# A change to a kernel

A Trainium2 kernel in raw Bass. Each change is traced through the code before it is run; then its result is given, and at the end why.

## The inputs

From the reference program:

~~~python
D_MODEL = 1024
BATCH = 1
SEQ = 256
DEPTH = 2
DEC_BATCH = 8
DEC_SEQ = 8
PAST_LEN = 2048
PAGE_SIZE = 128
N_A_LAYERS = DEPTH // 2
N_B_LAYERS = DEPTH - N_A_LAYERS
D_FF = 2816
CONV_W = 31
N_HEADS = 16
HEAD_DIM = D_MODEL // N_HEADS
N_KV = 4
GROUP = N_HEADS // N_KV
CMP_STRIDE = 16
L_CMP = 2 * CMP_STRIDE
CMP_HID = 128
SEL_BLK = 64
N_SELECT = 16
WINDOW = 512
W_BLK = 128
N_BAND = WINDOW // W_BLK + 1
SEL_QBLK = 16
N_KV_ROWS = 6
N_PAGED = 4
EPS = 1e-6
NEG = -1e30
FORCE = 1e9
F32 = jnp.float32
kernel_name = 'yoco_conformer_conv_nsa_step'
_drawn_inputs = setup_inputs
def setup_inputs(seed: int = 0) -> dict:
    key = jax.random.key(seed)
    ks = jax.random.split(key, 32)
    n_pages = PAST_LEN // PAGE_SIZE
    n_pool = (5 * DEC_BATCH * n_pages) // 4
    wbuf = min(WINDOW, PAST_LEN)
    def nrm(i, shape, scale=1.0):
        return jax.random.normal(ks[i], shape, F32) * scale
    page_table = jax.random.permutation(ks[3], n_pool)[:DEC_BATCH * n_pages]
    page_table = page_table.reshape(DEC_BATCH, n_pages).astype(jnp.int32)
    return {
        'x_prompt': nrm(0, (BATCH, SEQ, D_MODEL)),
        'x_sample': nrm(1, (DEC_BATCH, DEC_SEQ, D_MODEL)),
        'cache_kv': nrm(2, (n_pool, PAGE_SIZE, N_PAGED, N_KV, HEAD_DIM)),
        'page_table': page_table,
        'state_kv_win': nrm(4, (DEC_BATCH, wbuf, N_KV_ROWS - N_PAGED, N_KV, HEAD_DIM)),
        'state_conv': nrm(5, (N_A_LAYERS, DEC_BATCH, CONV_W - 1, D_MODEL), 0.5),
        'norm_g': 1.0 + nrm(6, (DEPTH, 3, D_MODEL), 0.02),
        'w_ff_in': nrm(7, (DEPTH, 2, D_MODEL, 2 * D_FF), D_MODEL ** -0.5),
        'w_ff_out': nrm(8, (DEPTH, 2, D_FF, D_MODEL), D_FF ** -0.5),
        'w_pw1': nrm(9, (N_A_LAYERS, D_MODEL, 2 * D_MODEL), D_MODEL ** -0.5),
        'w_dw': nrm(10, (N_A_LAYERS, CONV_W, D_MODEL), CONV_W ** -0.5),
        'b_dw': nrm(11, (N_A_LAYERS, D_MODEL), 0.01),
        'ln_g': 1.0 + nrm(12, (N_A_LAYERS, D_MODEL), 0.02),
        'ln_b': nrm(13, (N_A_LAYERS, D_MODEL), 0.01),
        'w_pw2': nrm(14, (N_A_LAYERS, D_MODEL, D_MODEL), D_MODEL ** -0.5),
        'g_kv': 1.0 + nrm(15, (D_MODEL,), 0.02),
        'w_kv': nrm(16, (D_MODEL, N_KV_ROWS * N_KV * HEAD_DIM), D_MODEL ** -0.5),
        'w_cmp1': nrm(17, (2, L_CMP, HEAD_DIM, CMP_HID), (L_CMP * HEAD_DIM) ** -0.5),
        'b_cmp1': nrm(18, (2, CMP_HID), 0.01),
        'w_cmp2': nrm(19, (2, CMP_HID, HEAD_DIM), CMP_HID ** -0.5),
        'b_cmp2': nrm(20, (2, HEAD_DIM), 0.01),
        'pe_cmp': nrm(21, (2, L_CMP, HEAD_DIM), 0.1),
        'w_qg': nrm(22, (N_B_LAYERS, D_MODEL, N_HEADS * HEAD_DIM + 3 * N_HEADS), D_MODEL ** -0.5),
        'w_o': nrm(23, (N_B_LAYERS, N_HEADS * HEAD_DIM, D_MODEL), (N_HEADS * HEAD_DIM) ** -0.5),
        'g_final': 1.0 + nrm(24, (D_MODEL,), 0.02),
    }
def setup_inputs(seed=0):
    import zlib
    import numpy as np
    out = dict(_drawn_inputs(seed))
    spreads = {}
    factors = {'b_dw': 4.247,
     'ln_g': 4.234,
     'ln_b': 8.0,
     'g_kv': 8.276,
     'b_cmp1': 59.328,
     'b_cmp2': 35.039,
     'g_final': 8.031,
     'pe_cmp': 6.192}
    for name, (base, spread) in spreads.items():
        noise = np.random.default_rng([zlib.crc32(name.encode()), seed]).standard_normal(out[name].shape)
        drawn = base * np.exp(spread * noise) if base else spread * noise
        out[name] = __import__('jax').numpy.asarray(drawn.astype(out[name].dtype))
    for name, factor in factors.items():
        out[name] = (out[name] * factor).astype(out[name].dtype)
    return out
~~~

## The kernel

This version passes the check below. Parts that the changes do not touch are left out, as marked.

~~~python
from contextlib import ExitStack
import numpy as np
import concourse.bass as bass
from concourse import mybir
from concourse.alu_op_type import AluOpType as ALU
ACT = mybir.ActivationFunctionType
F32 = mybir.dt.float32
F32R = mybir.dt.float32r
I32 = mybir.dt.int32
AX_X = mybir.AxisListType.X
P = 128
D = 1024
KT = D // P
SEQ = 256
NB = 8
NQ = 8
TS = NB * NQ
T = SEQ + TS
FF = 2816
FT = FF // P
TAPS = 31
# ... lines 22 to 30 left out
CS = 16
NCH = PAST // CS
NCP = SEQ // CS
# ... lines 34 to 48 left out
V_B1, V_B2, V_PE, V_ROWS = 88, 90, 91, 123
S_SEL, S_NEW, S_WIN, S_WNEW, S_CMP = 0, PAST, PAST + TS, PAST + TS + WIN, PAST + 2 * TS + WIN
S_COLS = S_CMP + P
CREDIT = 2
# ... lines 53 to 96 left out
class Phase:
    def __init__(self, n, dmas, cols, before):
        self.n, self.dmas, self.cols = n, dmas, cols
        self.base = before.end if before else 0
        self.loaded0 = before.loaded0 + 16 * before.dmas * before.n // 2 if before else 0
        self.end = self.base + n
    def upto(self, i, u, ahead=0):
        return i * 2 + (self.base + 2 * ahead + u + 1)
    def loaded(self, i, ahead=0):
        return i * (16 * self.dmas) + (self.loaded0 + 16 * self.dmas * (ahead + 1))
def slab_phases():
    up, down = (FT, 2, 2 * D), (2 * KT, 1, FT // 2 * P)
    wide = 2 * D
# ... lines 110 to 112 left out
    phases, last = {}, None
    for name, shape in order:
        last = phases[name] = Phase(*shape, last)
    return phases
class Seen:
    def __init__(self):
        self.n = {}
    def __getitem__(self, sem):
        return self.n.get(sem.name, 0)
    def add(self, sem, k=1):
        self.n[sem.name] = self[sem] + k
        return self[sem]
    def wait(self, eng, sem, k=1):
        eng.wait_ge(sem, self.add(sem, k))
def program(nc, ins, outs, where):
    with ExitStack() as ctx:
        def sb(name, *shape, dt=F32):
            return ctx.enter_context(nc.sbuf_tensor(name, list(shape), dt))
# ... lines 131 to 134 left out
        def sem(name):
            return ctx.enter_context(nc.semaphore(name))
        const = sb("const", P, where["sel_bias"][0])
        xT = sb("xT", P, KT, T)
        W = sb("W", P, 2, 2 * D)
        SF, SR = both("S", 8 * D)
        HF, HR = both("H", 2 * KT * T)
        GF, GR = both("G", 14968)
# ... lines 143 to 148 left out
        kT = sb("kT", P, 2, 2, T)
        w2 = sb("w2", P, 2, HD)
# ... lines 151 to 158 stand in the diff
        cst, cst_part = sb("cst", P, 2), sb("cst_part", P, 2)
        eps = sb("eps", P, 1)
        warm = sb("warm", P, 1)
        stat = sb("stat", P, 3, T)
        tmp = sb("tmp", P, 4, T)
        ptab = sb("ptab", P, NB, dt=I32)
        ptabf = sb("ptabf", P, NB)
        ptrow = sb("ptrow", 1, P, dt=I32)
# ... lines 167 to 174 left out
        PSA = ctx.enter_context(nc.psum_tensor("PSA", [P, 8, 512], F32))
        PS = [PSA[:, i, :] for i in range(8)]
# ... lines 177 to 179 left out
        ident, meanm = cn("ident"), cn("mean")
# ... lines 181 to 183 left out
        def area(a, at, *shape):
            n = int(np.prod(shape))
            names = "abcd"[:len(shape)]
            return a[:, at:at + n].rearrange(f"p ({' '.join(names)}) -> p {' '.join(names)}",
                                             **dict(zip(names, shape))) if len(shape) > 1 else a[:, at:at + n]
# ... lines 189 to 200 left out
        RAW, HI, LO = range(3)
        hR = [area(HR, p * KT * T, KT, T) for p in range(2)]
# ... lines 203 to 209 stand in the diff
        rowsf = rows[:, :, :, :].rearrange("p t c d -> p (t c d)")
        convS = rowsf[0:TS, 0:D]
        convP = rowsf[0:HIST, D:2 * D]
        hist = rowsf[0:120, 0:2 * D].rearrange("p (h d) -> p h d", h=2)
        vr = rowsf[:, 2 * D:2 * D + 3 * P]
        STG = [area(GF, 4720 + u * 4096, 8, 512) for u in range(2)]
# ... lines 216 to 222 stand in the diff
        pages = [area(GF, u * 4096, NPAGE, 256) for u in range(2)]
        kpg, vpg = pages
        STGp = [area(GF, u * 4096, 8, 512) for u in range(2)]
        qT = area(GF, 8192, KT, T)
        w1p = area(GF, 8192 + KT * T, 2, 16, P)
# ... lines 228 to 231 left out
        S = area(SF, 4096, S_COLS)
# ... lines 233 to 237 left out
        SP_ = area(SF, 4104, 4, 528)
        PTp = area(SF, 4104 + 4 * 528, 2, 5, P)
# ... lines 240 to 248 stand in the diff
            win_stored attn_in
            kt_turned kt_out0 kt_out1 s_scores s_biased c_max c_exp c_scaled imp_sum imp_sumout imp_ready
# ... lines 251 to 254 left out
        gathered = [sem("gathered0"), sem("gathered1")]
# ... lines 256 to 258 left out
        win_used = [sem("win_used0"), sem("win_used1")]
# ... lines 260 to 264 left out
        def load_pages(eng, b, c, page, used, loaded):
            eng.wait_ge(used, b + 1)
            eng.sem_inc(m["passed"], 1)
            for k in range(NPAGE):
                n = eng.value_load(ptrow[0:1, bass.ds(b * NPAGE + k, 1)], min_val=0, max_val=NPOOL - 1)
# ... lines 270 to 278 stand in the diff
            def ffn_up(layer, j):
                wi = ins["w_ff_in"][layer, j].rearrange("(k p) (h n) -> p k h n", p=P, h=2)
# ... lines 281 to 294 left out
            first, rest = slice(0, 2 * P), slice(2 * P, const.shape[1])
# ... lines 296 to 336 left out
            slabs("pw1", pw1)
            sp.wait_ge(m["lo_ready"], PH["pw1"].end + CREDIT)
# ... lines 339 to 350 stand in the diff
            wq = ins["w_qg"][0].rearrange("(k p) n -> p k n", p=P)
            def queries(i, u):
# ... lines 353 to 370 left out
            def load_keys(i, off):
                b, u = i * 2 + off, off % 2
                load_pages(sp, b, 2, kpg, K_used, K_loaded)
                sp.wait_ge(win_used[u], i + (off // 2 + 1))
                sp.sem_inc(m["passed"], 1)
                sp.dma_start(W[:, u, :], ins["state_kv_win"].rearrange("b (p r) c g d -> b p (r c g d)", r=WR)
                             [bass.ds(b, 1)].rearrange("a p c -> p (a c)")).then_inc(win_loaded[u], 16)
            load_keys(0, 0)
            with sp.Fori(0, NB // 2 - 1) as i:
# ... lines 380 to 393 stand in the diff
            pool.memset(eps[:, :], EPS).then_inc(m["pool_step"], 1)
            pool.memset(ones[:, :], 1.0).then_inc(m["pool_step"], 1)
            pool.memset(HF[:, 0:1], 0.0).then_inc(m["pool_step"], 1)
            pool.wait_ge(m["idx_ready"], 1)
            pool.wait_ge(m["evac_done"], OUTS_DOWN00 + CREDIT)
# ... lines 399 to 405 left out
                    pool.sem_inc(m["passed"], 1)
# ... lines 407 to 441 left out
        def pe_program(pe):
            seen = Seen()
# ... lines 444 to 446 left out
            def product(out, w, x, start, stop):
                pe.matmul(out, w[0], x[0], start=start, stop=False)
                pe.matmul(out, w[0], x[1], start=False, stop=False)
                return pe.matmul(out, w[1], x[0], start=False, stop=stop)
            def slabs(name, work, own_outs=True, first=None):
                ph, o = PH[name], outs_[0]
                def pair_of_slabs(i, first=None):
                    for u in range(2):
                        pe.wait_ge(m["lo_ready"], ph.upto(i, u) + CREDIT)
                        if own_outs:
                            pe.wait_ge(m["evac_done"], i * 2 + (o + u + 1))
                        work(i, u, first if u == 0 else None).then_inc(m["slab_used"], 1)
                pair_of_slabs(0, first)
                with pe.Fori(1, ph.n // 2) as i:
                    pair_of_slabs(i)
                outs_[0] += ph.n
# ... lines 463 to 478 left out
            def down(name):
                ph, o = PH[name], outs_[0]
# ... lines 481 to 497 left out
            def kv(i, u, first):
                for t, (at, n) in enumerate(TOK_TILES):
                    out = PS[2 * u][:, t * 256:t * 256 + 256] if t < 2 else PS[2 * u + 1][0:n, 0:256]
                    for k in range(KT):
                        if first and t == 0:
                            first(k)
# ... lines 504 to 512 stand in the diff
            def ffn(name, steps):
                if steps:
                    channel_mean((m["x_step"], steps))
# ... lines 516 to 545 stand in the diff
                    n = self.n
                    pe.wait_ge(m["gelu_ready"], b * 2 + 1)
# ... lines 548 to 552 left out
                    pe.wait_ge(m["gelu_ready"], b * 2 + 2)
                    for g in range(NKV):
                        out = PS[1][0:n, g * HD:g * HD + HD]
# ... lines 556 to 576 stand in the diff
            pe.wait_ge(m["consts_loaded"], 16)
            pe.wait_ge(m["x_loaded"], 32)
# ... lines 579 to 603 left out
            pe.wait_ge(m["vnew_ready"], 1)
            for k in range(KT):
                b, c = k // 4, (k % 4) * P
                pe.transpose(PS[b][0:TS, c:c + P], vnew[:, k, :], ident)
# ... lines 608 to 628 stand in the diff
            slabs("kv", kv, first=rows_in())
            pe.wait_ge(m["evac_done"], outs_[0] + CREDIT)
# ... lines 631 to 651 left out
            pe.matmul(PS[7][:, 0:3 * TS], cn("head_rows", NH), gsig[:, :], start=True, stop=True) \
# ... lines 653 to 660 stand in the diff
            for q in range(2):
                def unit(z, back, w):
                    return z * 4 + (16 * q + w + 1 - 4 * back)
                def scores(z, w):
# ... lines 665 to 671 left out
                    X, Y = PS[2 * (w % 2)], PS[2 * (w % 2) + 1]
# ... lines 673 to 727 left out
                pe.sem_inc(m["passed"], 1)
# ... lines 729 to 811 left out
            seen.wait(pe, m["h_ready"], 1)
            for g in range(6):
                t, h = g // 2, g % 2
                at, n = TOK_TILES[t]
                for k in range(4):
                    mm = pe.transpose(PS[g][0:n, k * P:k * P + P], oT[:, 4 * h + k, at:at + n], ident)
                mm.then_inc(m["y_turned"], 1)
        def act_program(act):
            seen = Seen()
            def warm_up(func):
                act.activation(warm[:, :], eps[:, :], func)
            def split(ph, i, u, ahead=0):
                act.wait_ge(slab_loaded[u], ph.loaded(i, ahead))
                act.wait_ge(m["slab_used"], ph.upto(i, u, ahead))
                act.activation(flat_slab[u][HI][:, 0:ph.cols], flat_slab[u][RAW][:, 0:ph.cols], ACT.Copy) \
                    .then_inc(m["hi_ready"], 1)
            def slabs(name, after, work=None):
                ph = PH[name]
                with act.Fori(0, ph.n // 2 - 1) as i:
                    for u in range(2):
                        if work:
                            work(i, u)
                        split(ph, i, u, 1)
                for u in range(2):
                    if work:
                        work(ph.n // 2 - 1, u)
                    if after:
                        split(PH[after], 0, u)
# ... lines 840 to 850 left out
            def rows_hi():
                for k in range(KT):
                    seen.wait(act, m["h_raw"])
                    act.activation(hR[0][:, k, :], tmp[:, k % 4, :], ACT.Copy).then_inc(m["h_hi"], 1)
            def ffn(name, after):
                rows_hi()
# ... lines 857 to 864 stand in the diff
                        self.loaded(b, t // 8)
# ... lines 866 to 881 stand in the diff
                        act.activation(hgel[:, c, 0:4 * self.n], PS[(7, 4)[c]][:, 0:4 * self.n], ACT.Gelu_apprx_tanh,
                                       bias=cst[:, c:c + 1]).then_inc(m["gelu_ready"], 1)
                def results(self, b):
                    n = self.n
                    act.wait_ge(m["kv_ready"], b * 2 + 1)
                    act.activation(self.kout(b), PS[0][:, 0:2 * n].rearrange("p (q n) -> p q n", q=2), ACT.Identity,
                                   bias=vecs[:, V_B2:V_B2 + 1]).then_inc(m["kv_out"], 1)
                    act.wait_ge(m["kv_ready"], b * 2 + 2)
# ... lines 890 to 900 stand in the diff
                            self.relay(after, t - 14)
                        if t in (6, 14):
                            act.wait_ge(m["rl_ready"], b * 16 + (8 + 8 * (t // 14)))
                            act.sem_inc(half_used[t // 14], 1)
                        if t == 1 and last is not None:
                            self.gelus(last)
# ... lines 907 to 913 stand in the diff
            for u in range(2):
                act.sem_inc(half_used[u], CREDIT_H)
            for k in range(KT):
                act.wait_ge(m["turned"], k + 1)
                act.activation(xT[:, k, :], PS[k][:, 0:T], ACT.Copy).then_inc(m["turned_out"], 1)
# ... lines 919 to 940 left out
            act.wait_ge(m["conv_turned"], 1)
            for h in range(2):
                act.activation(convS[:, 512 * h:512 * h + 512], PS[h][0:TS, :], ACT.Copy).then_inc(m["conv_rows"], 1)
                act.activation(convP[:, 512 * h:512 * h + 512], PS[2 + h][0:HIST, :], ACT.Copy) \
                    .then_inc(m["conv_rows"], 1)
            act.wait_ge(m["misc_loaded"], 16 * 7)
            act.activation(wgh[:, :, :], wg[:, :, :], ACT.Copy).then_inc(m["wg_hi"], 1)
# ... lines 948 to 966 stand in the diff
            cached.relay(0, 1)
            cached.batch(0, after=1)
# ... lines 969 to 983 stand in the diff
            for k in range(KT):
                if k < KT - 1:
# ... lines 986 to 991 stand in the diff
            root()
            rows_hi()
            slabs("kv", "up10")
            for i in range(4):
                act.wait_ge(m["kT_turned"], i + 1)
                act.activation(kT[:, i // 2, i % 2, :], PS[4 + i][:, 0:T], ACT.Copy).then_inc(m["kT_out"], 1)
# ... lines 998 to 1002 left out
            act.activation(gateP[:, :, :], PS[5][:, 0:96].rearrange("p (t n) -> p t n", t=2), ACT.Sigmoid) \
# ... lines 1004 to 1013 stand in the diff
            prompt.batch(NB)
            prompt.end(NB)
# ... lines 1016 to 1076 left out
            def batch_out(b):
                act.wait_ge(m["o_ready"], b + 1)
                act.activation(osb, PS[7][:, 0:256], ACT.Copy).then_inc(m["o_copied"], 1)
            batch_scores(0, None)
            with act.Fori(0, NB - 1) as b:
                batch_scores(b + 1, b)
# ... lines 1083 to 1095 stand in the diff
            root()
        def dve_program(dve):
            seen = Seen()
            steps = [0, 0]
            def did(ins):
                steps[1] += 1
                return ins.then_inc(m["dve_step"], 1)
            def settle():
                dve.wait_ge(m["dve_step"], steps[0] + steps[1])
            def low(u, upto, cols):
                dve.wait_ge(m["hi_ready"], upto)
                raw, hi, lo = [x[:, 0:cols] for x in flat_slab[u]]
                dve.tensor_tensor(lo, raw, hi, ALU.subtract).then_inc(m["lo_ready"], 1)
            def slabs(name, after, work):
                ph = PH[name]
                def one(i, u, nxt, ahead):
                    dve.wait_ge(m["slab_used"], ph.upto(i, u) + CREDIT)
                    work(i, u)
                    if nxt:
                        low(u, nxt.upto(i if ahead else 0, u, ahead), nxt.cols)
                with dve.Fori(0, ph.n // 2 - 1) as i:
                    for u in range(2):
                        one(i, u, ph, 1)
                for u in range(2):
                    one(ph.n // 2 - 1, u, PH[after] if after else None, 0)
                outs_[0] += ph.n
# ... lines 1122 to 1124 left out
                dve.tensor_tensor(tmp[:, 2 + slot, :], x, x, ALU.mult).then_inc(m["x_step"], 1)
                dve.wait_ge(m["x_step"], step + 1)
                dve.tensor_tensor(stat[:, 0, :], stat[:, 0, :], tmp[:, 2 + slot, :], ALU.add).then_inc(m["x_step"], 1)
            def down(name, after):
                ph, o, x0 = PH[name], outs_[0], x_steps[0]
                def tile(i, u, last=False):
# ... lines 1131 to 1133 left out
                    split = not last or after
# ... lines 1135 to 1138 left out
                    dve.scalar_tensor_tensor(x, PS[2 * u][:, 0:T], 0.5, x, ALU.mult, ALU.add).then_inc(m["evac_done"], 1)
# ... lines 1140 to 1156 left out
                    dve.tensor_tensor(t, PS[2 * u + 1][:, 0:T], tmp[:, u, :], ALU.mult).then_inc(m["gate_step"], 1)
                    dve.wait_ge(m["gate_step"], i * 4 + (g0 + 2 * u + 1))
                    dve.tensor_copy(hi, t).then_inc(m["gate_step"], 1)
                    dve.wait_ge(m["gate_step"], i * 4 + (g0 + 2 * u + 2))
                    dve.tensor_tensor(lo, t, hi, ALU.subtract).then_inc(m["evac_done"], 1)
# ... lines 1162 to 1168 left out
                    dve.tensor_tensor(x, PSA[:, 2 * u:2 * u + 2, 0:T], x, ALU.add).then_inc(m["evac_done"], 1)
# ... lines 1170 to 1180 left out
            def rows_lo(k, src):
                seen.wait(dve, m["h_hi"])
                dve.tensor_tensor(hR[1][:, k, :], src, hR[0][:, k, :], ALU.subtract).then_inc(m["h_ready"], 1)
# ... lines 1184 to 1234 left out
                dve.memset(x[:, :, :, 4 * P:4 * P + 2].bitcast(F32), 0.0)
            dve.wait_ge(m["evac_done"], outs_[0] + CREDIT)
# ... lines 1237 to 1247 stand in the diff
                        lambda tap: fullS[:, k, :, bass.ds(tap, NQ)])
            for k in range(KT):
                o1, i1, o2, i2 = conv_tiles(k)
# ... lines 1251 to 1283 stand in the diff
            dve.wait_ge(m["conv_stored"], 16 * (NB + 1))
            ffn("01", V_NORM + 16, "kv")
# ... lines 1286 to 1297 left out
            def queries(i, u):
                dve.tensor_scalar(qT[:, bass.ds(i * 4 + 2 * u, 2), :], PSA[:, 2 * u:2 * u + 2, 0:T], QSCALE, None,
                                  ALU.mult).then_inc(m["evac_done"], 1)
# ... lines 1301 to 1310 stand in the diff
            settle()
            dve.tensor_reduce(gateS[:, :, :], gm, AX_X, ALU.add).then_inc(m["gate_out"], 1)
            dve.wait_ge(m["kv_out"], 2 * (NB + 1))
# ... lines 1314 to 1396 left out
            def batch_scores(b):
# ... lines 1398 to 1435 left out
                def chunk(c):
                    dve.wait_ge(m["s_scores"], b * 6 + (c + 1))
                    at = 512 * (c - 1)
                    dst, bias = (S[:, at:at + 512], selb[:, at:at + 512]) if c < 5 else \
# ... lines 1440 to 1445 left out
                dve.sem_inc(m["passed"], 1)
                did(dve.max(out=top8[:, 0, :], in_=imp[:, 0, :]))
                settle()
                dve.sem_inc(m["passed"], 1)
# ... lines 1450 to 1452 left out
                dve.sem_inc(m["passed"], 1)
                did(dve.max(out=top8[:, 1, :], in_=imp[:, 1, :]))
                settle()
                dve.sem_inc(m["passed"], 1)
# ... lines 1457 to 1481 left out
            def batch_out(b):
                dve.wait_ge(m["o_turned"], b + 1)
                ob = PS[4][:, 256:512]
                for q in range(2):
                    for g in range(2):
# ... lines 1487 to 1490 left out
                        if q:
                            s.then_inc(m["o_out"], 1)
            batch_scores(0)
# ... lines 1494 to 1507 stand in the diff
            root()
            for k in range(KT):
# ... lines 1510 to 1536 left out
def kernel(**inputs):
# ... lines 1538 to 1541 left out
    arrays, ins = {}, {}
    for name, a in {**inputs, "const": table}.items():
        a = np.ascontiguousarray(a)
        arrays[f"in_{name}"] = a
        ins[name] = nc.dram_tensor(f"in_{name}", a.shape, mybir.dt.from_np(a.dtype), kind="ExternalInput").ap()
# ... lines 1547 to 1550 left out
~~~

## The check

Each version is built for the chip and then run in the instruction-level simulator with its race detector on. The run must end, and the outputs must be finite and agree with the reference within bounds. A version can fail by a data race, a semaphore race, a deadlock, NaN or inf, wrong values, a read of memory that it has not written, or a refusal by the build. The simulator fills memory that was never written with NaN and refuses most reads of bytes that still belong to an earlier tile.

## Change 1, to the kernel above

~~~diff
--- before.py
+++ after.py
@@ -151,8 +151,6 @@
         b2v = sb("b2v", 1, 256)
         ones = sb("ones", 1, P)
         wg = sb("wg", P, KT, 48)
-        neg_ident = sb("neg_ident", P, P, dt=F32R)
-        pes = sb("pes", P, 32, 2, dt=F32R)
         wgh, wgl = sb("wgh", P, KT, 48, dt=F32R), sb("wgl", P, KT, 48, dt=F32R)
         vecs = sb("vecs", P, V_ROWS)
         wdw = sb("wdw", P, TAPS * KT)
@@ -203,7 +201,6 @@
         gR = [area(GR, p * FT * T, FT, T) for p in range(2)]
         oT = area(HF, KT * T, KT, T)
         csum = oT
-        sq = area(HF, 0, KT, T)
         xin = area(GF, 0, 3, D)
         full = area(GF, 0, KT, FULL_W)
         fullS = full[:, :, PROMPT_W:].rearrange("p k (b r) -> p k b r", b=NB)
@@ -216,7 +213,7 @@
         w1 = W[:, :, :].rearrange("p c (j h) -> p c j h", h=P)
         w1s = [area(SR, part * 4096, 2, 16, P) for part in range(2)]
         RTs = area(HR, 0, 2, 2, 514), area(GR, 12912, 2, 2, 514)
-        RTp = area(HR, 0, 2, 2, 66), area(HR, KT * T, 2, 2, 66)
+        RTp = area(HF, 0, 2, 2, 66)
         hgel = area(W[:, 1, :], 0, 2, 512)
         RL = area(W[:, 1, :], 1024, 2, 512)
         vnew = stat[:, :, :].rearrange("p a t -> p (a t)")[:, 0:KT * TS].rearrange("p (k t) -> p k t", k=KT)
@@ -240,9 +237,9 @@
         qsl = area(SF, 4104 + 4 * 528 + 1280, 2, 256)
         yout = area(SF, 0, 3, D)
         PH = slab_phases()
-        names = """hi_ready lo_ready x_step gate_step h_raw h_hi w1_loaded w1p_loaded w1_high w1_low rt_high rt_low wg_hi cst_ready passed kv_stored conv_stored consts_loaded vecs_loaded x_loaded misc_loaded hist_loaded slab_used evac_done act_glu
+        names = """hi_ready lo_ready x_step gate_step h_raw h_hi w1_loaded w1p_loaded w1_high w1_low rt_high wg_hi cst_ready passed kv_stored conv_stored consts_loaded vecs_loaded x_loaded misc_loaded hist_loaded slab_used evac_done act_glu
             turned turned_out sq_ready ssum_ready mean_ready std_ready rstd_ready h_ready setup_done
-            conv_step conv_init hist_out cen_ready idx_ready slot_ready rt_turned rt_ready rl_ready vnew_ready z_ready gelu_ready
+            conv_step ln_step hist_out cen_ready idx_ready slot_ready rt_turned rt_ready rl_ready vnew_ready z_ready gelu_ready
             kv_ready kv_out conv_turned conv_rows stored kT_turned kT_out prow_loaded q_ready
             gate_logits gate_sig gate_spread gate_out gate_mul dve_step
             qsl_ready p_scores p_biased p_max p_exp p_scaled p_turned p_PT p_out o_evac oP_turned oP_out
@@ -270,9 +267,14 @@
                 src = cache[bass.ds(n, 1), :, c, :, :].rearrange("a t g d -> t (a g d)")
                 eng.dma_start(page[:, k, :], src).then_inc(loaded, 16)
         def sp_program(sp):
-            def slabs(name, load):
+            def slabs(name, load, first=None):
                 ph = PH[name]
-                with sp.Fori(0, ph.n // 2) as i:
+                if first:
+                    for u in range(2):
+                        for sem_, n in first[u]:
+                            sp.wait_ge(sem_, n)
+                        load(0, u)
+                with sp.Fori(1 if first else 0, ph.n // 2) as i:
                     for u in range(2):
                         sp.wait_ge(m["lo_ready"], ph.upto(i, u))
                         load(i, u)
@@ -339,12 +341,12 @@
             for c in range(2):
                 sp.dma_start(w1[:, c, :, :], ins["w_cmp1"][c].rearrange("(j s) d h -> (s d) j h", s=2)) \
                   .then_inc(m["w1_loaded"], 16)
-            sp.wait_ge(m["kv_out"], 2 * NB)
             def wide(src):
                 def load(i, u):
                     sp.dma_start(W256[u][RAW], src[:, :, bass.ds(i * 512 + u * 256, 256)]).then_inc(slab_loaded[u], 16)
                 return load
-            slabs("pw2", wide(ins["w_pw2"][0].rearrange("(k p) n -> p k n", p=P)))
+            slabs("pw2", wide(ins["w_pw2"][0].rearrange("(k p) n -> p k n", p=P)),
+                  first=[[(m["w1_low"], 2), (m["cst_ready"], 2)], [(m["kv_out"], 2 * NB)]])
             ffn(0, 1)
             slabs("kv", wide(ins["w_kv"].rearrange("(k p) n -> p k n", p=P)))
             ffn(1, 0)
@@ -380,14 +382,13 @@
                 for u in range(2):
                     load_keys(i, u + 1)
             load_keys(NB // 2 - 1, 1)
-            sp.wait_ge(m["o_out"], 2 * NB)
             wo = ins["w_o"][0].rearrange("(q g z d) n -> q g d z n", q=2, g=2, z=NZ)
             def out_proj(i, u):
                 for q in range(2):
                     for g in range(2):
                         sp.dma_start(W256[u][RAW][g * HD:g * HD + HD, q * NZ:q * NZ + NZ, :],
                                      wo[q, g, :, :, bass.ds(i * 512 + u * 256, 256)]).then_inc(slab_loaded[u], 16)
-            slabs("o", out_proj)
+            slabs("o", out_proj, first=[[(win_used[u], 1 + NB // 2)] for u in range(2)])
             ffn(1, 1)
         CREDIT_H = 1
         def pool_program(pool):
@@ -504,9 +505,9 @@
                         mm = product(out, [x[:, k, at:at + n] for x in hR], [W256[u][p][:, k, :] for p in (HI, LO)],
                                      k == 0, k == KT - 1)
                 return mm
-            def channel_mean(ready):
+            def channel_mean(ready, bank=4):
                 seen.wait(pe, *ready)
-                pe.matmul(PS[4][:, 0:T], meanm, stat[:, 0, :], start=True, stop=True).then_inc(m["mean_ready"], 1)
+                pe.matmul(PS[bank][:, 0:T], meanm, stat[:, 0, :], start=True, stop=True).then_inc(m["mean_ready"], 1)
             def rows_in():
                 n = seen.add(m["h_ready"], KT) - KT
                 return lambda k: pe.wait_ge(m["h_ready"], n + k + 1)
@@ -516,30 +517,27 @@
                 slabs("up" + name, gated, first=rows_in())
                 down("down" + name)
             class Compression:
-                def __init__(self, n, RT):
-                    self.n, self.RT = n, RT
+                def __init__(self, n, layer):
+                    self.n, self.layer = n, layer
                 def turn(self, b, t):
                     n, c = self.n, t % 2
                     pe.wait_ge(m["rt_ready"], b * 16 + (t + 1))
                     pe.wait_ge(m["rl_ready"], b * 16 + (t + 1))
                     for g in range(NKV):
-                        tr = pe.matmul(PS[5 + c][:, g * n:g * n + n], RL[0:n, c, g * P:g * P + P], ident[0:n, 0:n],
-                                       start=g == 0, stop=g == 3, is_transpose=True)
+                        tr = pe.transpose(PS[5 + c][:, g * n:g * n + n], RL[0:n, c, g * P:g * P + P], ident[0:n, 0:n])
                     tr.then_inc(m["rt_turned"], 1)
-                def low_part(self, b, t):
-                    n, j, c = self.n, t // 2, t % 2
-                    pe.wait_ge(m["rt_high"], b * 16 + (t + 1))
-                    pe.matmul(PS[5 + c][:, 0:4 * n], neg_ident[:, :], self.RT[0][:, j % 2, c, 0:4 * n], start=False,
-                              stop=True, skip_group_check=True).then_inc(m["rt_low"], 1)
                 def first_layer(self, b, t):
                     n, j, c = self.n, t // 2, t % 2
                     pe.wait_ge(m["rt_ready"], b * 16 + (t + 1 + CREDIT))
-                    if t < 2 and not (isinstance(b, int) and b == 0):
-                        pe.wait_ge(m["gelu_ready"], b * 2 + (c - 1))
+                    if t < 2:
+                        if isinstance(b, int) and b == 0:
+                            pe.wait_ge(m["w1_low"], c + 1)
+                        else:
+                            pe.wait_ge(m["gelu_ready"], b * 2 + (c - 1))
                     z = PS[(7, 4)[c]][:, 0:4 * n]
                     for h in range(2):
-                        mm = product(z, [w[:, c, 8 * h + j, :] for w in w1s],
-                                     [x[:, j % 2, c, h:4 * n + h] for x in self.RT], t < 2 and h == 0, j == 7 and h == 1)
+                        mm = self.layer(z, c, 8 * h + j, lambda x: x[:, j % 2, c, h:4 * n + h], t < 2 and h == 0,
+                                        j == 7 and h == 1)
                     if t >= 14:
                         mm.then_inc(m["z_ready"], 1)
                 def second_layer(self, b):
@@ -556,21 +554,18 @@
                         pe.matmul(out, ones[0:1, 0:n], b2v[0:1, g * HD:g * HD + HD], start=True, stop=False)
                         mm = pe.matmul(out, hgel[:, 1, g * n:g * n + n], w2[:, 1, :], start=False, stop=True)
                     mm.then_inc(m["kv_ready"], 1)
-                def batch(self, b, last=None):
+                def batch(self, b, last=None, at12=None):
                     for t in range(16):
                         self.turn(b, t)
-                        if t:
-                            self.low_part(b, t - 1)
-                        elif last is not None:
-                            self.low_part(last, 15)
                         if t > 1:
                             self.first_layer(b, t - 2)
                         elif last is not None:
                             self.first_layer(last, 14 + t)
                         if t == 4 and last is not None:
                             self.second_layer(last)
+                        if t == 12 and at12:
+                            at12()
                 def end(self, b):
-                    self.low_part(b, 15)
                     self.first_layer(b, 14)
                     self.first_layer(b, 15)
                     self.second_layer(b)
@@ -608,21 +603,22 @@
                 mm = pe.transpose(PS[2 + b][0:HIST, c:c + P], full[:, k, PROMPT_W - HIST:PROMPT_W], ident)
             mm.then_inc(m["conv_turned"], 1)
             pe.wait_ge(m["conv_rows"], 4)
-            pe.wait_ge(m["w1_low"], 1)
-            pe.wait_ge(m["misc_loaded"], 16 * 7)
+            pe.wait_ge(m["w1_loaded"], 32)
             for c in range(2):
                 for j in range(16):
-                    for part in range(2):
-                        mm = pe.matmul(PS[3][:, 2 * c:2 * c + 2], w1s[part][:, c, j, :], pes[:, 16 * c + j, :],
-                                       start=j == 0 and part == 0, stop=j == 15 and part == 1)
+                    mm = pe.matmul(PS[3][:, c:c + 1], w1[:, c, j, :], vecs[:, V_PE + 16 * c + j:V_PE + 16 * c + j + 1],
+                                   start=j == 0, stop=j == 15)
             mm.then_inc(m["turned"], 1)
-            cached = Compression(P, RTs)
+            pe.wait_ge(m["cst_ready"], 2)
+            pe.wait_ge(m["misc_loaded"], 16 * 7)
+            cached = Compression(P, lambda z, c, j, rows_, start, stop: product(
+                z, [w[:, c, j, :] for w in w1s], [rows_(x) for x in RTs], start, stop))
             cached.batch(0)
-            with pe.Fori(0, NB - 1) as b:
+            with pe.Fori(0, NB - 2) as b:
                 cached.batch(b + 1, b)
+            cached.batch(NB - 1, NB - 2, lambda: channel_mean((m["ssum_ready"], 1), 3))
             cached.end(NB - 1)
-            channel_mean((m["ssum_ready"], 1))
-            channel_mean((m["ssum_ready"], 1))
+            channel_mean((m["ln_step"], KT))
             slabs("pw2", pair, first=rows_in())
             ffn("01", SQ)
             channel_mean((m["x_step"], SQ))
@@ -653,8 +649,9 @@
                 .then_inc(m["gate_spread"], 1)
             pe.wait_ge(m["evac_done"], outs_[0] + CREDIT)
             pe.wait_ge(m["gate_out"], 1)
-            pe.wait_ge(m["w1_low"], 2)
-            prompt = Compression(NCP, RTp)
+            pe.wait_ge(m["w1p_loaded"], 32)
+            prompt = Compression(NCP, lambda z, c, j, rows_, start, stop: pe.matmul(
+                z, w1p[:, c, j, :], rows_(RTp), start=start, stop=stop))
             prompt.batch(NB)
             prompt.end(NB)
             pe.wait_ge(m["kv_out"], 2 * (NB + 1))
@@ -857,8 +854,9 @@
                 glu("up" + name, "down" + name, 0, ACT.Silu)
                 slabs("down" + name, after)
             class Compression:
-                def __init__(self, n, RT, halves, loaded, kout, vout):
-                    self.n, self.RT, self.halves, self.loaded, self.kout, self.vout = n, RT, halves, loaded, kout, vout
+                def __init__(self, n, RT, out_sem, halves, loaded, kout, vout):
+                    self.n, self.RT, self.out_sem, self.halves, self.loaded = n, RT, out_sem, halves, loaded
+                    self.kout, self.vout = kout, vout
                 def relay(self, b, t):
                     n, j, c = self.n, t // 2, t % 2
                     if t % 8 == 0:
@@ -866,16 +864,11 @@
                     src = self.halves[j // 4][0:n, 2 * (j % 4):2 * (j % 4) + 2, c * 256:c * 256 + 256]
                     act.activation(RL[0:n, c, :].rearrange("p (g s d) -> p s g d", g=NKV, s=2),
                                    src.rearrange("p s (g d) -> p s g d", g=NKV), ACT.Copy).then_inc(m["rl_ready"], 1)
-                def high_part(self, b, t):
+                def turned_out(self, b, t):
                     n, j, c = self.n, t // 2, t % 2
                     act.wait_ge(m["rt_turned"], b * 16 + (t + 1))
-                    act.activation(self.RT[0][:, j % 2, c, 0:4 * n], PS[5 + c][:, 0:4 * n], ACT.Copy) \
-                        .then_inc(m["rt_high"], 1)
-                def low_part(self, b, t):
-                    n, j, c = self.n, t // 2, t % 2
-                    act.wait_ge(m["rt_low"], b * 16 + (t + 1))
-                    act.activation(self.RT[1][:, j % 2, c, 0:4 * n], PS[5 + c][:, 0:4 * n], ACT.Copy) \
-                        .then_inc(m["rt_ready"], 1)
+                    act.activation(self.RT[:, j % 2, c, 0:4 * n], PS[5 + c][:, 0:4 * n], ACT.Copy) \
+                        .then_inc(self.out_sem, 1)
                 def gelus(self, b):
                     for c in range(2):
                         act.wait_ge(m["z_ready"], b * 2 + (c + 1))
@@ -890,11 +883,7 @@
                     act.activation(self.vout(b), PS[1][0:n, 0:256], ACT.Copy).then_inc(m["kv_out"], 1)
                 def batch(self, b, last=None, after=None):
                     for t in range(16):
-                        self.high_part(b, t)
-                        if t:
-                            self.low_part(b, t - 1)
-                        elif last is not None:
-                            self.low_part(last, 15)
+                        self.turned_out(b, t)
                         if t < 14:
                             self.relay(b, t + 2)
                         elif after is not None:
@@ -907,7 +896,6 @@
                         if t == 6 and last is not None:
                             self.results(last)
                 def end(self, b):
-                    self.low_part(b, 15)
                     self.gelus(b)
                     self.results(b)
             act.sem_inc(m["rt_ready"], CREDIT)
@@ -948,19 +936,13 @@
             act.wait_ge(m["w1_loaded"], 32)
             for c in range(2):
                 act.activation(w1s[0][:, c, :, :], w1[:, c, :, :], ACT.Copy).then_inc(m["w1_high"], 1)
-            act.activation(pes[:, :, 0], vecs[:, V_PE:V_PE + 32], ACT.Copy)
-            act.activation(neg_ident[:, :], ident, ACT.Copy, scale=-1.0).then_inc(m["w1_high"], 1)
             act.wait_ge(m["turned"], KT + 8)
             for c in range(2):
-                act.activation(cst_part[:, c:c + 1], PS[3][:, 2 * c:2 * c + 1], ACT.Identity,
+                act.activation(cst[:, c:c + 1], PS[3][:, c:c + 1], ACT.Identity,
                                bias=vecs[:, V_B1 + c:V_B1 + c + 1]).then_inc(m["cst_ready"], 1)
-                act.wait_ge(m["cst_ready"], 2 * c + 1)
-                act.activation(cst[:, c:c + 1], PS[3][:, 2 * c + 1:2 * c + 2], ACT.Identity,
-                               bias=cst_part[:, c:c + 1]) \
-                    .then_inc(m["cst_ready"], 1)
-            act.wait_ge(m["cst_ready"], 4)
+            act.wait_ge(m["cst_ready"], 2)
             warm_up(ACT.Gelu_apprx_tanh)
-            cached = Compression(P, RTs, STG, lambda b, u: act.wait_ge(gathered[u], b * 128 + 128),
+            cached = Compression(P, RTs[0], m["rt_high"], STG, lambda b, u: act.wait_ge(gathered[u], b * 128 + 128),
                                  lambda b: kcT[:, bass.ds(b, 1), :, :].rearrange("p a q n -> p (a q) n"),
                                  lambda b: vc[:, bass.ds(b, 1), :].rearrange("p a n -> p (a n)"))
             cached.relay(0, 0)
@@ -969,15 +951,19 @@
             with act.Fori(0, NB - 2) as b:
                 cached.batch(b + 1, b, b + 2)
             cached.batch(NB - 1, NB - 2)
-            cached.end(NB - 1)
             seen.wait(act, m["mean_ready"])
-            seen.wait(act, m["cen_ready"])
-            act.activation(sq[:, :, :], csum[:, :, :], ACT.Square).then_inc(m["sq_ready"], 1)
-            for u in range(2):
-                split(PH["pw2"], 0, u)
+            cached.gelus(NB - 1)
+            split(PH["pw2"], 0, 0)
+            cached.results(NB - 1)
+            for k in range(KT):
+                seen.wait(act, m["cen_ready"])
+                if k >= 4:
+                    act.wait_ge(m["ln_step"], k - 3)
+                act.activation(tmp[:, k % 4, :], csum[:, k, :], ACT.Square).then_inc(m["sq_ready"], 1)
             root()
-            seen.wait(act, m["cen_ready"])
+            warm_up(ACT.Silu)
             def silu(k):
+                seen.wait(act, m["cen_ready"])
                 act.activation(csum[:, k, :], csum[:, k, :], ACT.Silu, scale=vecs[:, V_LNG + k:V_LNG + k + 1],
                                bias=vecs[:, V_LNB + k:V_LNB + k + 1]).then_inc(m["h_raw"], 1)
             silu(0)
@@ -986,6 +972,7 @@
                     silu(k + 1)
                 seen.wait(act, m["h_raw"])
                 act.activation(hR[0][:, k, :], csum[:, k, :], ACT.Copy).then_inc(m["h_hi"], 1)
+            split(PH["pw2"], 0, 1)
             slabs("pw2", "up01")
             root()
             ffn("01", "kv")
@@ -1004,10 +991,8 @@
                 .then_inc(m["gate_sig"], 1)
             act.wait_ge(m["gate_logits"], 2)
             act.activation(gsig[:, :], PS[6][0:NH, 0:3 * TS], ACT.Sigmoid).then_inc(m["gate_sig"], 1)
-            act.wait_ge(m["w1p_loaded"], 32)
-            act.activation(w1s[0][:, :, :, :], w1p[:, :, :, :], ACT.Copy).then_inc(m["w1_high"], 1)
             warm_up(ACT.Gelu_apprx_tanh)
-            prompt = Compression(NCP, RTp, STGp, lambda b, u: act.wait_ge(m["prow_loaded"], 32),
+            prompt = Compression(NCP, RTp, m["rt_ready"], STGp, lambda b, u: act.wait_ge(m["prow_loaded"], 32),
                                  lambda b: kcTp[:, :, :], lambda b: vcp[:, :])
             prompt.relay(NB, 0)
             prompt.relay(NB, 1)
@@ -1083,13 +1068,14 @@
                 batch_out(b)
             for g in range(6):
                 probs_out(NB - 1, g)
+            act.wait_ge(m["pt_out"], 6 * NB + CREDIT)
+            split(PH["o"], 0, 0)
             batch_out(NB - 1)
             act.wait_ge(m["o_out"], 2 * NB)
             act.wait_ge(m["oP_out"], 4)
             for k in range(KT):
                 act.activation(hR[0][:, k, :], oT[:, k, :], ACT.Copy).then_inc(m["h_hi"], 1)
-            for u in range(2):
-                split(PH["o"], 0, u)
+            split(PH["o"], 0, 1)
             slabs("o", "up11")
             root()
             ffn("11", None)
@@ -1237,11 +1223,6 @@
             dve.wait_ge(m["hist_out"], 4)
             dve.tensor_copy(vnew.rearrange("p k (b r) -> p k b r", b=NB), fullS[:, :, :, HIST:]) \
                 .then_inc(m["vnew_ready"], 1)
-            for c in range(2):
-                dve.wait_ge(m["w1_high"], c + 1)
-                dve.tensor_tensor(w1s[1][:, c, :, :], w1[:, c, :, :], w1s[0][:, c, :, :], ALU.subtract)
-            dve.wait_ge(m["w1_high"], 3)
-            dve.tensor_tensor(pes[:, :, 1], vecs[:, V_PE:V_PE + 32], pes[:, :, 0], ALU.subtract).then_inc(m["w1_low"], 1)
             def conv_tiles(k):
                 return (csum[:, k, 0:SEQ], lambda tap: full[:, k, bass.ds(tap, SEQ)],
                         csum[:, k, SEQ:].rearrange("p (b r) -> p b r", b=NB),
@@ -1251,33 +1232,65 @@
                 for o, x in ((o1, i1(0)), (o2, i2(0))):
                     dve.tensor_scalar(o, x, wdw[:, k:k + 1], vecs[:, V_BDW + k:V_BDW + k + 1], ALU.mult, ALU.add) \
                         .then_inc(m["conv_step"], 1)
-            with dve.Fori(0, TAPS - 1) as j:
-                for k in range(KT):
+            for c in range(2):
+                dve.wait_ge(m["w1_high"], c + 1)
+                dve.tensor_tensor(w1s[1][:, c, :, :], w1[:, c, :, :], w1s[0][:, c, :, :], ALU.subtract) \
+                    .then_inc(m["w1_low"], 1)
+            TAPS_AT_ONCE = 4
+            def compression_step(b, t):
+                j, c = t // 2, t % 2
+                dve.wait_ge(m["rt_high"], b * 16 + (t + 1))
+                dve.tensor_tensor(RTs[1][:, j % 2, c, 0:4 * P], PS[5 + c][:, 0:4 * P], RTs[0][:, j % 2, c, 0:4 * P],
+                                  ALU.subtract).then_inc(m["rt_ready"], 1)
+            def convolution_step(b, t):
+                a = t // 4
+                for k in range(2 * (t % 4), 2 * (t % 4) + 2):
                     o1, i1, o2, i2 = conv_tiles(k)
                     for h, (o, x) in enumerate(((o1, i1), (o2, i2))):
-                        dve.wait_ge(m["conv_step"], j * 16 + (2 * k + h + 1))
-                        dve.scalar_tensor_tensor(o, x(j + 1), wdw[:, bass.ds(j * KT + (KT + k), 1)], o,
+                        dve.wait_ge(m["conv_step"], b * (16 * TAPS_AT_ONCE) + (16 * a + 2 * k + h + 1))
+                        dve.scalar_tensor_tensor(o, x(b * TAPS_AT_ONCE + (a + 1)),
+                                                 wdw[:, bass.ds(b * (TAPS_AT_ONCE * KT) + (a * KT + KT + k), 1)], o,
                                                  ALU.mult, ALU.add).then_inc(m["conv_step"], 1)
-            dve.wait_ge(m["conv_step"], 16 * TAPS)
-            dve.wait_ge(m["conv_turned"], 1)
-            dve.tensor_reduce(stat[:, 0, :], csum[:, :, :].rearrange("p k t -> p t k"), AX_X, ALU.add) \
-                .then_inc(m["ssum_ready"], 1)
+            with dve.Fori(0, NB - 1) as b:
+                for t in range(16):
+                    compression_step(b, t)
+                    convolution_step(b, t)
+            left = (TAPS - 1 - (NB - 1) * TAPS_AT_ONCE) * 4
+            for t in range(16):
+                compression_step(NB - 1, t)
+                if t < left:
+                    convolution_step(NB - 1, t)
+                if t == left:
+                    dve.wait_ge(m["conv_step"], 16 * TAPS)
+                    dve.wait_ge(m["conv_turned"], 1)
+                    dve.tensor_reduce(stat[:, 0, :], csum[:, :, :].rearrange("p k t -> p t k"), AX_X, ALU.add) \
+                        .then_inc(m["ssum_ready"], 1)
             seen.wait(dve, m["mean_ready"])
-            mu = PSA[:, 4:5, 0:T].broadcast_to([P, KT, T])
-            dve.tensor_tensor(csum[:, :, :], csum[:, :, :], mu, ALU.subtract).then_inc(m["cen_ready"], 1)
-            seen.wait(dve, m["sq_ready"])
-            dve.tensor_reduce(stat[:, 0, :], sq[:, :, :].rearrange("p k t -> p t k"), AX_X, ALU.add) \
-                .then_inc(m["ssum_ready"], 1)
-            for u in range(2):
-                low(u, PH["pw2"].base + u + 1, PH["pw2"].cols)
+            did(dve.memset(stat[:, 0, :], 0.0))
+            settle()
+            for k in range(KT + 1):
+                if k < KT:
+                    dve.tensor_tensor(csum[:, k, :], csum[:, k, :], PS[3][:, 0:T], ALU.subtract) \
+                        .then_inc(m["cen_ready"], 1)
+                if k:
+                    seen.wait(dve, m["sq_ready"])
+                    if k > 1:
+                        dve.wait_ge(m["ln_step"], k - 1)
+                    dve.tensor_tensor(stat[:, 0, :], stat[:, 0, :], tmp[:, (k - 1) % 4, :], ALU.add) \
+                        .then_inc(m["ln_step"], 1)
+            low(0, PH["pw2"].base + 1, PH["pw2"].cols)
             root()
-            dve.tensor_tensor(csum[:, :, :], csum[:, :, :], stat[:, 2:3, :].broadcast_to([P, KT, T]), ALU.mult) \
-                .then_inc(m["cen_ready"], 1)
+            for k in range(KT):
+                dve.tensor_tensor(csum[:, k, :], csum[:, k, :], stat[:, 2, :], ALU.mult).then_inc(m["cen_ready"], 1)
+                if k == 0:
+                    did(dve.memset(stat[:, 0, :], 0.0))
+                if k > 1:
+                    rows_lo(k - 2, csum[:, k - 2, :])
+            rows_lo(KT - 2, csum[:, KT - 2, :])
+            rows_lo(KT - 1, csum[:, KT - 1, :])
+            low(1, PH["pw2"].base + 2, PH["pw2"].cols)
             dve.wait_ge(m["wg_hi"], 1)
-            dve.tensor_tensor(wgl[:, :, :], wg[:, :, :], wgh[:, :, :], ALU.subtract)
-            did(dve.memset(stat[:, 0, :], 0.0))
-            for k in range(KT):
-                rows_lo(k, csum[:, k, :])
+            did(dve.tensor_tensor(wgl[:, :, :], wg[:, :, :], wgh[:, :, :], ALU.subtract))
             settle()
             residual_pair("pw2", "up01")
             root()
@@ -1301,10 +1314,7 @@
             slabs("q", None, queries)
             dve.wait_ge(m["evac_done"], outs_[0] + CREDIT)
             dve.wait_ge(m["gate_spread"], 1)
-            for x in RTp:
-                dve.memset(x[:, :, :, 4 * NCP:4 * NCP + 2].bitcast(F32), 0.0)
-            dve.wait_ge(m["w1_high"], 4)
-            dve.tensor_tensor(w1s[1][:, :, :, :], w1p[:, :, :, :], w1s[0][:, :, :, :], ALU.subtract).then_inc(m["w1_low"], 1)
+            dve.memset(RTp[:, :, :, 4 * NCP:4 * NCP + 2], 0.0)
             gm = tmp[:, 1, 0:3 * TS].rearrange("p (n q) -> p n q", q=NQ)
             own = cn("own_query").rearrange("p (a q) -> p a q", a=1).broadcast_to([P, 3 * NB, NQ])
             did(dve.tensor_tensor(gm, PS[7][:, 0:3 * TS].rearrange("p (n q) -> p n q", q=NQ), own, ALU.mult))
@@ -1494,14 +1504,14 @@
             with dve.Fori(0, NB - 1) as b:
                 batch_scores(b + 1)
                 batch_out(b)
+            low(0, PH["o"].base + 1, PH["o"].cols)
             batch_out(NB - 1)
             steps[0], steps[1] = 0, sbase + NB * SSTEPS
             for k in range(KT):
                 rows_lo(k, oT[:, k, :])
             did(dve.memset(stat[:, 0, :], 0.0))
             settle()
-            for u in range(2):
-                low(u, PH["o"].base + u + 1, PH["o"].cols)
+            low(1, PH["o"].base + 2, PH["o"].cols)
             residual_pair("o", "up11")
             root()
             ffn("11", V_NORM + 40, None)
~~~

### Trace

1. Hunks in order.
- Allocation: `neg_ident` and `pes` go; `cst_part` stays, unused.
- Views: `sq` goes; `RTp` becomes one plain fp32 area of HF.
- Semaphores: `rt_low` and `conv_init` go, `ln_step` comes.
- sp: `slabs` gains `first`. pw2 slab 0 waits `w1_low` 2 and `cst_ready` 2; slab 1 waits `kv_out` 16. The o slabs wait `win_used[u]`.
- PE: `channel_mean` gets a bank. Compression loses `low_part` and takes a `layer` function; batch 0 waits `w1_low` c+1. The constant is formed by fp32 matmuls from raw `w1` and `vecs` into PS[3] columns 0 and 1. The first layer norm mean moves into the last batch, into PS[3]. The prompt layer reads `w1p` directly.
- ACT: `turned_out` replaces the high and low parts. `cst` takes one step per column. Splits, squares and silus are reordered.
- DVE: the `w1s[1]` subtractions move after the first tap. The convolution is interleaved with the low parts of RTs. The layer norm goes per k. The `low` calls for pw2 and o move.

2. PS[3] for the constant. Old contents are the `conv_turned` transposes, read by ACT. PE waits `conv_rows` 4 before writing, which closes that. Column 1's `start` clears only bits of the bank, not data, as the Trainium skill's PSUM page states, and column 0's group is finished by then. ACT reads after `turned` KT+8, and PE waits `cst_ready` 2 before the batches, so the later mean in PS[3] cannot overtake the read. Operands are fp32 in SBUF: `w1[:, c, j, :]` is 128 by 128, the `vecs` column 128 by 1. `vecs` reaches PE through earlier norms: DVE used its rows before `h_ready`. Closed.

3. The removed waits around `w1`. The old PE had `pe.wait_ge(m["w1_low"], 1)` before the constant's matmuls. That one wait also meant that `turned` KT+8 came after DVE's subtractions on `w1`. The new PE has `pe.wait_ge(m["w1_loaded"], 32)` instead. So `turned` no longer says anything of the DVE subtractions. What relied on it?

4. Who overwrites `w1`? `w1` is W[:, 0:2, 0:2048], with `w1[:, 1]` being all of W[:, 1, 0:2048]. The compression lays two overlays on it: `hgel = area(W[:, 1, :], 0, 2, 512)`, columns 0 to 1023, and `RL = area(W[:, 1, :], 1024, 2, 512)`, columns 1024 to 2047. DVE reads all of it:
`dve.tensor_tensor(w1s[1][:, c, :, :], w1[:, c, :, :], w1s[0][:, c, :, :], ALU.subtract)`, after `w1_high` c+1, incrementing `w1_low`.

5. hgel first. Its first write follows `z_ready` 1, which follows first-layer steps through t = 14. Step 1 of those waits `w1_low` 2 on PE. Ordered.

6. RL. Its first writes are `cached.relay(0, 0)` and `cached.relay(0, 1)` on ACT. ACT's order is: wait `w1_loaded` 32; two `w1_high` copies; wait `turned` KT+8; two `cst` activations; wait `cst_ready` 2; `warm_up`; relay(0, 0). Relay(0, 0) waits `gathered[0]` 128 and then writes RL[:, 0, :], which is W[:, 1, 1024:1536], that is `w1[:, 1, 8:12, :]`. Relay(0, 1) writes `w1[:, 1, 12:16, :]`.
Is there a chain from `w1_low` 2 to these writes?
- `cst_ready` is ACT's own increment.
- `turned` comes from PE, which waited `vnew_ready`, `conv_rows` 4 and `w1_loaded` 32. DVE increments `vnew_ready` before the subtractions; the other two come from ACT and DMA.
- `gathered[0]` comes from Pool's gathers of the first half. The printed Pool waits are `idx_ready` and `evac_done` at OUTS_DOWN00 + CREDIT, far earlier; the rest of that loop is left out, and ACT's `CREDIT_H` increments of `half_used` are given at the start.
- The waits on `w1_low` are in sp's pw2 load and in PE's `first_layer` for batch 0, at t = 2 and t = 3. Both come too late for relay(0, 0) and relay(0, 1).
No printed chain exists.

7. How close are the two in time? DVE must run sixteen first-tap operations, then c = 0, then c = 1. The subtraction for c = 1 cannot start before `w1_high` 2. By the skill's VectorE page an fp32 `tensor_tensor` of 2048 elements takes about 2.3 µs, so c = 1 can begin up to 2.3 µs after `w1_high` 2 and run as long again. ACT in that time needs `turned`, whose 64-odd tiny matmuls (32 here, one column each) could already be done, two small activations and a Gelu table load of about 2.7 µs. The read and the write are near each other, and even where times miss, no semaphore orders them. In the losing order `w1s[1]` for c = 1 receives relayed cache rows in place of weights.

8. Correction to step 7: the matmul count is 32 in all (2 by 16), not 64. The conclusion is unchanged.

9. Compression slots. For step t, ACT writes RTs[0] slot (t//2) % 2 after `rt_turned` t+1; PE issued `first_layer(t-4)` before that transpose, and matmuls complete in program order. DVE's `RTs[1]` write follows `rt_high` t+1. PE's turn t+2 into PS[5+c] waits `rt_ready` t+3 with two credits, so it follows DVE's step t, which follows ACT's read. Batch 0, batch 3 and batch 7 give the same arithmetic. Closed by `pe.wait_ge(m["rt_ready"], b * 16 + (t + 1))`.

10. Convolution counts. Trip b = 0, t = 0: k = 0, 1 wait `conv_step` 1 to 4, met by the first tap. At b = 6, a = 3 the tap is 28. Then `left` = (30 − 28) · 4 = 8, so the last batch does taps 29 and 30 in t 0 to 7. At t = 8 the wait for 16 · 31 = 496 matches 16 + 30 · 16. Closed.

11. Mean in the last batch. PE waits `ssum_ready` 1 at t = 12; DVE gives it at t = 8 and needs only rt steps up to 8. No cycle. The later mean in PS[4] waits `ln_step` 8, which follows ACT's squares, which follow `cached.gelus(NB - 1)`, the last reader of PS[4]. Closed.

12. tmp in the squares: k ≥ 4 waits `ln_step` k−3, so slot k % 4 was added already. `stat` row 0 is zeroed after `mean_ready`, and `settle` precedes the adds. Closed.

13. pw2 slab 0 goes into W[:, 0], after `w1_low` 2 and `cst_ready` 2, so both readers of `w1[:, 0]` are done. This shows which guard covers half 0; half 1 is guarded by `kv_out` for the slab, not for RL.

14. Weighing. One fault is found: ACT's first relays write RL over `w1[:, 1, 8:16, :]` while DVE's subtraction for c = 1 may still have to read it. The order was lost with PE's `w1_low` wait before the constant. It is met at the start of the compression, before any output, and it is unordered on every schedule, so the race detector is expected to report a data race. Wrong values are only the possible consequence.

Verdict before the run: it fails with a data race (chance of passing: 8 in 100).

### Result

The version failed with a data race.

~~~text
RaceCondition: Single-core race (core 0)
WRITE(W) without proper synchronization with prior op READ(W) which is DVE instruction #236, but this WRITE is only synchronized with DVE instructions through #218.
Prior Instruction I-3867 : DVE TensorTensor wait:S[w1_high]>=2 out=[dt.float32r@S_f32r_set+6144:[[8192, 128], [1, 2048]]] in=[dt.float32@W_set+2048:[[4096, 128], [1, 2048]], dt.float32r@S_f32r_set+2048:[[8192, 128], [1, 2048]]] op=AluOpType.subtract  update:S[w1_low]++1
Current Instruction I-2453 : ACT Activation wait:S[gathered0]>=128 out=[dt.float32@W_set+3072:[[4096, 128], [64, 2], [128, 4], [1, 64]]] in=[dt.float32@G_f32_set+4720:[[14968, 128], [512, 2], [1, 256]], 0, 1, 0] func=ActivationFunctionType.Copy  update:S[rl_ready]++1
~~~

## Why change 1 failed

Another version passed the same check. Against the failing version (the hunks that bear on the fault; 2 others are left out):

~~~diff
--- before.py
+++ after.py
@@ -531,7 +531,7 @@
                     pe.wait_ge(m["rt_ready"], b * 16 + (t + 1 + CREDIT))
                     if t < 2:
                         if isinstance(b, int) and b == 0:
-                            pe.wait_ge(m["w1_low"], c + 1)
+                            pe.wait_ge(m["w1_low"], 2)
                         else:
                             pe.wait_ge(m["gelu_ready"], b * 2 + (c - 1))
                     z = PS[(7, 4)[c]][:, 0:4 * n]
@@ -934,13 +936,14 @@
             act.wait_ge(m["misc_loaded"], 16 * 7)
             act.activation(wgh[:, :, :], wg[:, :, :], ACT.Copy).then_inc(m["wg_hi"], 1)
             act.wait_ge(m["w1_loaded"], 32)
-            for c in range(2):
+            for c in (1, 0):
                 act.activation(w1s[0][:, c, :, :], w1[:, c, :, :], ACT.Copy).then_inc(m["w1_high"], 1)
             act.wait_ge(m["turned"], KT + 8)
             for c in range(2):
                 act.activation(cst[:, c:c + 1], PS[3][:, c:c + 1], ACT.Identity,
                                bias=vecs[:, V_B1 + c:V_B1 + c + 1]).then_inc(m["cst_ready"], 1)
             act.wait_ge(m["cst_ready"], 2)
+            act.wait_ge(m["w1_low"], 1)
             warm_up(ACT.Gelu_apprx_tanh)
             cached = Compression(P, RTs[0], m["rt_high"], STG, lambda b, u: act.wait_ge(gathered[u], b * 128 + 128),
                                  lambda b: kcT[:, bass.ds(b, 1), :, :].rearrange("p a q n -> p (a q) n"),
@@ -1232,8 +1235,8 @@
                 for o, x in ((o1, i1(0)), (o2, i2(0))):
                     dve.tensor_scalar(o, x, wdw[:, k:k + 1], vecs[:, V_BDW + k:V_BDW + k + 1], ALU.mult, ALU.add) \
                         .then_inc(m["conv_step"], 1)
-            for c in range(2):
-                dve.wait_ge(m["w1_high"], c + 1)
+            for i, c in enumerate((1, 0)):
+                dve.wait_ge(m["w1_high"], i + 1)
                 dve.tensor_tensor(w1s[1][:, c, :, :], w1[:, c, :, :], w1s[0][:, c, :, :], ALU.subtract) \
                     .then_inc(m["w1_low"], 1)
             TAPS_AT_ONCE = 4
~~~

PE's removed `pe.wait_ge(m["w1_low"], 1)` before the constant put `turned` KT+8, and so ACT's relays, behind DVE's subtractions from `w1`. The new wait, `w1_loaded` 32, covers only the load. RL starts at column 1024 of `W[:, 1, :]`, which is element 3072 of W: the out address of I-2453, `cached.relay(0, 0)` with `gathered0` 128. I-3867, the c = 1 subtraction, reads 2048 elements from 2048, so up to 4095. ACT is ordered only through DVE #218, and the read is #236. The gap of 18 fits sixteen first taps and two subtractions after `vnew_ready` (likely).

In the repair both engines take c = 1 first, and ACT waits `w1_low` 1 before the relays. That increment now means that `w1[:, 1]` has been read, by ACT's copy as well. PE's wait becomes `w1_low` 2, because c = 0 now comes second. These cure the race.

The deciding rule, from the message and the code: a write over a buffer that another compute engine reads needs a semaphore chain from that engine's last read. The Trainium skill's big-picture page calls unsynced access by engines a real hazard, so a chip could form `w1s[1]` from cache rows (not run).

The trace in hindsight. Steps 4 and 6 decided it: step 4 quoted the subtraction that the message prints, and step 6 named relay(0, 0), its columns and the missing chain.

Step 7 says c = 1 "can begin up to 2.3 µs after `w1_high` 2". That is no bound: sixteen first-tap operations and the c = 0 subtraction precede it on DVE, so it can start later still. Its "64-odd" matmuls were corrected to 32 in step 8. Step 13's "both readers of `w1[:, 0]`" are three: ACT's copy, DVE and PE; its waits cover all.

Step 6 judged Pool partly past left-out lines; the message's #218 settles that `gathered0` carries no later DVE order. Step 2's ordering of `vecs` rested on left-out lines. The printed hunks of the repair leave the code of steps 9 to 12 alone (2 hunks are not shown), and it passed, in the simulator only.

To carry over. When a change replaces a wait on a compute step by a wait on the load before it, list every later write on other engines that was ordered through the old wait, overlays such as `RL` on `w1` included, and find a new chain for each.
